# RoPE rework: q/k weight columns reordered at split time, half swap moved to ScalarE, operand duplication moved to the Pool DMA queue

A Trainium2 kernel in Tile, reviewed for correctness before it was run.

## The reference

~~~python
import math
import jax, jax.numpy as jnp
from jax import lax
import numpy as np
D_MODEL = 1024
BATCH = 1
SEQ = 512
DEPTH = 2
CONV_A_WIDTH = 512
CONV_A_KERNEL = 31
CONV_B_WIDTH = 512
CONV_B_KERNEL = 3
N_HEADS = 8
HEAD_DIM = 64
V_HEAD_DIM = 2 * HEAD_DIM
ATTN_QK_WIDTH = N_HEADS * 2 * HEAD_DIM
ATTN_V_WIDTH = N_HEADS * V_HEAD_DIM
Q_BLOCK = 128
ROPE_THETA = 10000.0
N_BRANCHES = 3
D_FF = 4 * D_MODEL
N_ADA = 6
NORM_EPS = 1e-6
IN_SIZES = (2 * CONV_A_WIDTH,
            3 * CONV_B_WIDTH,
            ATTN_QK_WIDTH,
            ATTN_QK_WIDTH,
            ATTN_V_WIDTH,
            N_BRANCHES * D_MODEL)
D_IN_PROJ = sum(IN_SIZES)
IN_SPLITS = tuple(int(s) for s in np.cumsum(IN_SIZES)[:-1])
kernel_name = "hybrid_conv_shortconv_diffattn_block"
def rmsnorm(x, g):
    xf = x.astype(jnp.float32)
    y = xf * lax.rsqrt(jnp.mean(xf * xf, axis=-1, keepdims=True) + NORM_EPS)
    return (y * g.astype(jnp.float32)).astype(x.dtype)
def layernorm(x, g, b):
    xf = x.astype(jnp.float32)
    mu = jnp.mean(xf, axis=-1, keepdims=True)
    var = jnp.mean(jnp.square(xf - mu), axis=-1, keepdims=True)
    y = (xf - mu) * lax.rsqrt(var + NORM_EPS)
    return (y * g.astype(jnp.float32) + b.astype(jnp.float32)).astype(x.dtype)
def modulate(h, shift, scale):
    return h * (1.0 + scale[:, None, :]) + shift[:, None, :]
def causal_depthwise_conv(x, w):
    k = w.shape[0]
    return lax.conv_general_dilated(
        x, w[:, None, :].astype(x.dtype), window_strides=(1,), padding=[(k - 1, 0)],
        dimension_numbers=('NWC', 'WIO', 'NWC'), feature_group_count=x.shape[-1])
def rope_tables(positions, dtype):
    inv_freq = ROPE_THETA ** (-jnp.arange(0, HEAD_DIM, 2, dtype=jnp.float32) / HEAD_DIM)
    ang = positions.astype(jnp.float32)[..., None] * inv_freq
    cos = jnp.cos(ang)[:, :, None, None, :].astype(dtype)
    sin = jnp.sin(ang)[:, :, None, None, :].astype(dtype)
    return cos, sin
def apply_rope(t, cos, sin):
    t1, t2 = jnp.split(t, 2, axis=-1)
    return jnp.concatenate([t1 * cos - t2 * sin, t2 * cos + t1 * sin], axis=-1)
def diff_attention(q, k, v, lam, subln_g, lambda_init):
    bsz, seq = q.shape[0], q.shape[1]
    scale = HEAD_DIM ** -0.5
    outs = []
    for i in range(seq // Q_BLOCK):
        lo, hi = i * Q_BLOCK, (i + 1) * Q_BLOCK
        qb, kb, vb = q[:, lo:hi], k[:, :hi], v[:, :hi]
        s = jnp.einsum('bqhcd,bkhcd->bhcqk', qb, kb).astype(jnp.float32) * scale
        mask = (lo + jnp.arange(Q_BLOCK))[:, None] >= jnp.arange(hi)[None, :]
        p = jax.nn.softmax(jnp.where(mask, s, -jnp.inf), axis=-1)
        a = p[:, :, 0] - lam * p[:, :, 1]
        outs.append(jnp.einsum('bhqk,bkhd->bqhd', a.astype(vb.dtype), vb))
    o = jnp.concatenate(outs, axis=1)
    o = rmsnorm(o, subln_g) * (1.0 - lambda_init)
    return o.reshape(bsz, seq, N_HEADS * V_HEAD_DIM)
def setup_inputs(seed: int = 0) -> dict:
    key = jax.random.key(seed)
    ks = iter(jax.random.split(key, 32))
    f32 = jnp.float32
    def nrm(shape, scale):
        return jax.random.normal(next(ks), shape, f32) * scale
    def gain(shape):
        return 1.0 + nrm(shape, 0.02)
    L, D = DEPTH, D_MODEL
    x = jax.random.normal(next(ks), (BATCH, SEQ, D), f32)
    c = jax.random.normal(next(ks), (BATCH, D), f32)
    offset = jax.random.randint(next(ks), (BATCH, 1), 0, SEQ, dtype=jnp.int32)
    positions = (offset + jnp.arange(SEQ, dtype=jnp.int32)[None, :]).astype(jnp.int32)
    return {
        "x": x,
        "c": c,
        "positions": positions,
        "w_ada": nrm((L, D, N_ADA * D), 0.5 * D ** -0.5),
        "b_ada": nrm((L, N_ADA * D), 0.02),
        "norm_mix_g": gain((L, D)),
        "w_in": nrm((L, D, D_IN_PROJ), D ** -0.5),
        "conv_a_w": nrm((L, CONV_A_KERNEL, CONV_A_WIDTH), CONV_A_KERNEL ** -0.5),
        "conv_a_b": nrm((L, CONV_A_WIDTH), 0.02),
        "ln_a_g": gain((L, CONV_A_WIDTH)),
        "ln_a_b": nrm((L, CONV_A_WIDTH), 0.02),
        "w_a_out": nrm((L, CONV_A_WIDTH, D), CONV_A_WIDTH ** -0.5),
        "conv_b_w": nrm((L, CONV_B_KERNEL, CONV_B_WIDTH), CONV_B_KERNEL ** -0.5),
        "w_b_out": nrm((L, CONV_B_WIDTH, D), CONV_B_WIDTH ** -0.5),
        "lam_q1": nrm((L, HEAD_DIM), 0.1),
        "lam_k1": nrm((L, HEAD_DIM), 0.1),
        "lam_q2": nrm((L, HEAD_DIM), 0.1),
        "lam_k2": nrm((L, HEAD_DIM), 0.1),
        "subln_g": gain((L, V_HEAD_DIM)),
        "w_c_out": nrm((L, ATTN_V_WIDTH, D), ATTN_V_WIDTH ** -0.5),
        "w_out": nrm((L, D, D), D ** -0.5),
        "norm_mlp_g": gain((L, D)),
        "w_ff1": nrm((L, D, D_FF), D ** -0.5),
        "w_ff2": nrm((L, D_FF, D), D_FF ** -0.5),
        "final_g": gain((D,)),
    }
def reference(x, c, positions, w_ada, b_ada, norm_mix_g, w_in, conv_a_w, conv_a_b,
              ln_a_g, ln_a_b, w_a_out, conv_b_w, w_b_out, lam_q1, lam_k1, lam_q2,
              lam_k2, subln_g, w_c_out, w_out, norm_mlp_g, w_ff1, w_ff2, final_g):
    bsz, seq, _ = x.shape
    cos, sin = rope_tables(positions, x.dtype)
    c_act = jax.nn.silu(c)
    for l in range(DEPTH):
        lambda_init = 0.8 - 0.6 * math.exp(-0.3 * l)
        ada = jnp.einsum('bd,de->be', c_act, w_ada[l]) + b_ada[l]
        sh_m, sc_m, g_m, sh_f, sc_f, g_f = jnp.split(ada, N_ADA, axis=-1)
        h = modulate(rmsnorm(x, norm_mix_g[l]), sh_m, sc_m)
        proj = jnp.einsum('bsd,de->bse', h, w_in[l])
        a_in, b_in, q, k, v, gate_pre = jnp.split(proj, IN_SPLITS, axis=-1)
        a = jax.nn.glu(a_in, axis=-1)
        a = causal_depthwise_conv(a, conv_a_w[l]) + conv_a_b[l]
        a = jax.nn.silu(layernorm(a, ln_a_g[l], ln_a_b[l]))
        y_a = jnp.einsum('bsc,cd->bsd', a, w_a_out[l])
        bg, cg, xb = jnp.split(b_in, 3, axis=-1)
        y_b = jnp.einsum('bsc,cd->bsd', bg * causal_depthwise_conv(cg * xb, conv_b_w[l]), w_b_out[l])
        q = apply_rope(q.reshape(bsz, seq, N_HEADS, 2, HEAD_DIM), cos, sin)
        k = apply_rope(k.reshape(bsz, seq, N_HEADS, 2, HEAD_DIM), cos, sin)
        v = v.reshape(bsz, seq, N_HEADS, V_HEAD_DIM)
        lam = (jnp.exp(jnp.sum(lam_q1[l].astype(jnp.float32) * lam_k1[l].astype(jnp.float32)))
               - jnp.exp(jnp.sum(lam_q2[l].astype(jnp.float32) * lam_k2[l].astype(jnp.float32)))
               + lambda_init)
        o = diff_attention(q, k, v, lam, subln_g[l], lambda_init)
        y_c = jnp.einsum('bsc,cd->bsd', o, w_c_out[l])
        g_a, g_b, g_c = jnp.split(jax.nn.sigmoid(gate_pre), N_BRANCHES, axis=-1)
        merged = g_a * y_a + g_b * y_b + g_c * y_c
        x = x + g_m[:, None, :] * jnp.einsum('bsd,de->bse', merged, w_out[l])
        h = modulate(rmsnorm(x, norm_mlp_g[l]), sh_f, sc_f)
        f = jnp.square(jax.nn.relu(jnp.einsum('bsd,df->bsf', h, w_ff1[l])))
        x = x + g_f[:, None, :] * jnp.einsum('bsf,fd->bsd', f, w_ff2[l])
    return rmsnorm(x, final_g)
_drawn_inputs = setup_inputs
def setup_inputs(seed=0):
    import zlib
    import numpy as np
    out = dict(_drawn_inputs(seed))
    spreads = {}
    factors = {'norm_mix_g': 4.813,
     'conv_a_b': 64.0,
     'ln_a_g': 200.0,
     'ln_a_b': 200.0,
     'lam_q1': 3.419,
     'lam_k1': 12.233,
     'lam_q2': 3.21,
     'lam_k2': 4.491,
     'subln_g': 200.0,
     'norm_mlp_g': 21.234,
     'final_g': 25.121}
    for name, (base, spread) in spreads.items():
        noise = np.random.default_rng([zlib.crc32(name.encode()), seed]).standard_normal(out[name].shape)
        drawn = base * np.exp(spread * noise) if base else spread * noise
        out[name] = __import__('jax').numpy.asarray(drawn.astype(out[name].dtype))
    for name, factor in factors.items():
        out[name] = (out[name] * factor).astype(out[name].dtype)
    return out
~~~

## The kernel before

This version passed the check below.

Parts that the change does not touch are left out, as marked.

~~~python
import heapq
import math
from contextlib import ExitStack
import concourse.bass as bass
import concourse.tile as tile
from concourse import mybir
from concourse.masks import make_identity
from concourse._compat import with_exitstack
F32 = mybir.dt.float32
F32R = mybir.dt.float32r
I32 = mybir.dt.int32
AF = mybir.ActivationFunctionType
ALU = mybir.AluOpType
AX = mybir.AxisListType
P = 128
D = 1024
S = 512
L = 2
KD = D // P
NTB = S // P
NH = 8
DFF = 4096
CA_K = 31
CB_K = 3
EPS = 1e-6
NEG = -1.0e30
NF = 3
STEP = 4096
WDELAY = 1
LAM = 2
ON_DVE = ((2, 3), (1, 5), (8, 3), (3, 7))
START = (
    "i0 a0 y1 x1 a1 a2 y0 i1 y2 a3 v0 a4 x2 v7 y3 a5 v5 e0 y4 y7 y6 y5 v3 n h2 d0 r0 h0 l2 z "
    "h3 a6 l0 s0 c0 h1 l3 l1 x6 b t0 q0 m0 e1 d1 h4 x4 h7 l4 h6 e2 r1 l6 p2 p3 s1 a7 c1 p0 t1 "
    "p1 q1 r2 h5 d2 h8 m1 h9 s2 c2 l5 p6 h12 p5 h11 l8 l7 t2 e3 p4 d3 p7 h13 q2 m2 r3 l11 l9 "
    "l12 h10 l10 h14 s3 c3 p8 h15 t3 i2 l14 p11 p9 l15 q3 m3 p10 p12 l13 h16 p13 l16 p14 p15"
)
QSTEP, COMB, AWAIT, PWAIT, PERIOD = 2, 2, 3, 4, 9
CPACE, ADA0, ADA1, APACE = 0.71, 2.36, 2.19, 1.62
ADA_BR = 0
FIRST = 2
RWAIT = 2
RDELAY = (0, 1, 1)
CLOSE_MLP = (
    "P1a0 P0a0 P0a1 R0a P2a0 P2a1 R2a P1a1 S2a R1a S1a S0a P0b0 P0b1 C0a X0 V0a R0b P1b0 B0a "
    "P1b1 U3a U0a P2b0 U2a R1b L0a L3a U1a P2b1 U5a L2a L1a X1 F0a0 F1a0 R2b S0b U4a S1b U7a "
    "S2b C0b U6a L5a L4a V0b L6a F2a0 B0b L7a U1b U0b U3b U2b F1a1 L0b L1b L3b U6b F0a1 L2b "
    "U4b F2a1 U5b F0b0 U7b L4b F1b0 L5b L6b L7b F0b1 F2b0 F1b1 X2 F2b1"
)
CLOSE_MIX = (
    "P1a0 P0a0 P0a1 R0a P2a0 P2a1 R2a P1a1 S2a R1a S1a S0a P0b0 P0b1 C0a X0 V0a R0b P1b0 B0a "
    "P1b1 U3a U0a P2b0 U2a R1b L0a L3a U1a P2b1 U5a L2a L1a X1 F0a0 F1a0 R2b S0b U4a S1b U7a "
    "S2b C0b U6a L5a L4a V0b L6a F2a0 B0b L7a U1b U0b U3b U2b F1a1 L0b L1b L3b U6b F0a1 L2b "
    "U4b F2a1 U5b F0b0 U7b L4b F1b0 L5b L6b L7b F0b1 F2b0 F1b1 X2 F2b1"
)
C_BADA, C_NMIX, C_NMLP, C_CAB, C_LNG, C_LNB, C_CBW, C_SUB, C_FG = 0, 48, 56, 64, 68, 72, 76, 88, 89
NROW = 97
SH_M, SC_M, G_M, SH_F, SC_F, G_F = range(6)
@with_exitstack
def kernel_body(
    ctx: ExitStack,
    tc: tile.TileContext,
    x, c, positions, w_ada, b_ada, norm_mix_g, w_in, conv_a_w, conv_a_b,
    ln_a_g, ln_a_b, w_a_out, conv_b_w, w_b_out, lam_q1, lam_k1, lam_q2,
    lam_k2, subln_g, w_c_out, w_out, norm_mlp_g, w_ff1, w_ff2, final_g,
    rope_c, out,
):
    nc = tc.nc
    V, A, T, G = nc.vector, nc.scalar, nc.tensor, nc.gpsimd
    PS = bass.MemoryType.PSUM
    const = ctx.enter_context(tc.tile_pool(name="const", bufs=1))
    xpool = ctx.enter_context(tc.tile_pool(name="xpool", bufs=1))
    slots = ctx.enter_context(tc.tile_pool(name="slots", bufs=1))
    wraw = ctx.enter_context(tc.tile_pool(name="wraw", bufs=2))
    wpool = ctx.enter_context(tc.tile_pool(name="wpool", bufs=3))
    adap = ctx.enter_context(tc.tile_pool(name="adap", bufs=3))
    small = ctx.enter_context(tc.tile_pool(name="small", bufs=4))
    psum = ctx.enter_context(tc.tile_pool(name="psum", bufs=1, space=PS))
# ... lines 79 to 82 left out
    SLOTS = dict(h=16, qk=16, o=8, v=8, at=5, cv=8, f=7)
    def slot(tag, dt=F32, shape=None):
        return slots.tile(shape or [P, S], dt, tag=tag, name=nm(tag), bufs=SLOTS[tag])
    def ftile(dt=F32, shape=None):
        return slot("f", dt, shape)
    def ps_mm():
        return psum.tile([P, S], F32, tag="mm", name=nm("mm"), bufs=3)
    def ps_s():
        return psum.tile([P, S], F32, tag="s", name=nm("s"), bufs=2)
    def ps_t():
        return psum.tile([P, S], F32, tag="t", name=nm("t"), bufs=3)
    def stile(n, dt=F32):
        return small.tile([P, n], dt, tag="st", name=nm("st"), bufs=24)
# ... lines 96 to 100 left out
    def run_due():
        while tasks and tasks[0][0] <= clock[0]:
            g = heapq.heappop(tasks)[2]
            try:
# ... lines 105 to 124 left out
    ident = const.tile([P, P], F32, name="ident")
    make_identity(nc, ident)
    inv1024 = const.tile([P, 1], F32, name="inv1024")
    V.memset(inv1024, 1.0 / D)
    inv512 = const.tile([P, 1], F32, name="inv512")
    V.memset(inv512, 1.0 / 512)
    ones1 = const.tile([P, 1], F32, name="ones1")
    V.memset(ones1, 1.0)
    nhalf = const.tile([P, 4], F32, name="nhalf")
    V.memset(nhalf, -0.5)
    mask = const.tile([P, S], F32, name="mask")
# ... lines 136 to 140 left out
    prm, caw = {}, {}
    written = set()
    def params(l, eng=None):
        prm[l] = const.tile([P, NROW], F32, name=f"prm{l}")
# ... lines 145 to 158 left out
        )
        for gi, grp in enumerate(groups):
            c0, n = grp[0][0], sum(g[1] for g in grp)
            prow = ftile(F32, [n, P])
            for r0, m_, src in grp:
                G.dma_start(prow[r0 - c0 : r0 - c0 + m_, :], src)
            yield 15
# ... lines 166 to 174 left out
    def taps(l):
        crow = ftile(F32, [CA_K * 4, P])
        G.dma_start(crow, conv_a_w[l].rearrange("k (a p) -> (k a) p", p=P))
        yield 4
# ... lines 179 to 181 left out
        caw[l] = const.tile([P, CA_K * 4], F32, name=f"caw{l}")
        V.tensor_scalar(out=caw[l], in0=pt[:, : CA_K * 4], scalar1=0.5, scalar2=None, op0=ALU.mult)
    lam_init = [0.8 - 0.6 * math.exp(-0.3 * l) for l in range(L)]
    nlam = const.tile([P, 2], F32, name="nlam")
    subg = const.tile([P, 2], F32, name="subg")
    def lambdas():
# ... lines 188 to 194 left out
        V.tensor_reduce(out=ls[0:1, :], in_=lq.rearrange("p l j d -> p (l j) d"), op=ALU.add, axis=AX.X)
        ones = ftile(F32, [1, P])
        V.memset(ones, 1.0)
        yield 1
        A.activation(le[0:1, :], ls[0:1, :], AF.Exp)
        yield 1
        for l in range(L):
            V.scalar_tensor_tensor(
                out=ll[0:1, l : l + 1], in0=le[0:1, 2 * l + 1 : 2 * l + 2], scalar=-lam_init[l],
                in1=le[0:1, 2 * l : 2 * l + 1], op0=ALU.add, op1=ALU.subtract)
        yield 2
        pt = ps_t()
# ... lines 207 to 210 left out
    ada = [const.tile([P, 48], F32, name=f"ada{l}") for l in range(L)]
    gsc = [const.tile([P, 16], F32, name=f"gsc{l}") for l in range(L)]
    cact = const.tile([P, 8], F32, name="cact")
    ada_known = [set() for _ in range(L)]
    def ada_done(l, q, n, sm):
        v = q // 8
        dst = ada[l][:, q : q + n]
        ada_known[l].update(range(q, q + n))
        assert (l, 1 if v == SC_F else 0) in written and (l, 0) in written
        V.tensor_tensor(dst, sm, prm[l][:, C_BADA + q : C_BADA + q + n], op=ALU.add)
        if v in (SC_M, SC_F):
# ... lines 222 to 233 left out
    def ada_task(vs, pace):
        todo = [(l, v, half, k) for l, v in vs for half in range(2) for k in range(8)]
        raw, fetched = [], [0]
        def fetch():
            if fetched[0] == len(todo):
                return
            l, v, half, k = todo[fetched[0]]
            fetched[0] += 1
            r = adap.tile([P, 512], F32, tag="araw", name=nm("araw"))
            nc.sync.dma_start(r, w_ada[l, k * P : k * P + P, v * D + half * 512 : v * D + half * 512 + 512])
            raw.append(r)
        def total(part, l, q):
            yield 1
# ... lines 247 to 258 left out
        for l, v, half, k in todo:
            while hold[0] or not raw:
                yield 1
            r = raw.pop(0)
            if k == 0:
                part = r
# ... lines 265 to 270 left out
            if n:
                yield n
    def wspecs(l):
        s = []
        wi = w_in[l]
        for hp in range(NH // 2):
            s.append(((wi, 2560 + hp * 256, 8), (wi, 3584 + hp * 256, 8)))
            s.append((wi, 4608 + hp * 256, -8))
        for j in range(2):
            s.append((wi, j * 256, 8))
            s.append((wi, 512 + j * 256, 8))
        for j in range(2):
            for base in (1536, 2048, 1024):
                s.append((wi, base + j * 256, 8))
        for br, wb, kk in ((2, w_c_out, 8), (1, w_b_out, 4), (0, w_a_out, 4)):
            for j in range(4):
                s.append(((wi, 5632 + br * 1024 + j * 256, 8), (wb[l], j * 256, kk)))
        for j in range(4):
            s.append((w_out[l], j * 256, 8))
        for ch in range(4):
            last = l == L - 1 and ch == 3
            s += [(w_ff1[l], ch * 1024 + j * 256, 8) for j in range(4)]
            s += [(w_ff2[l][ch * 1024 : (ch + 1) * 1024, :], j * 256, -8 if last else 8) for j in range(4)]
        return s
    specs, chunks = [], []
    for l in range(L):
        for sp in wspecs(l):
            grp = sp if isinstance(sp[0], tuple) else (sp,)
            chunks += [(len(specs) + g, hh) for hh in range(2) for g in range(len(grp))]
            specs += grp
    raws, wready = [], []
    wnext, spare = [0], set()
    def raw_issue():
        if len(raws) < len(specs):
            src, c0, kk = specs[len(raws)]
            raw = wraw.tile([P, 8, 256], F32, tag="raw", name=nm("raw"))
            nc.sync.dma_start(raw[:, : abs(kk), :],
                              src[:, c0 : c0 + 256].rearrange("(k p) e -> p k e", p=P))
            raws.append(raw)
    def w_split(extra=None):
        if wnext[0] >= len(chunks):
            return
        n, hh = chunks[wnext[0]]
        wnext[0] += 1
        raw, kk = raws[n], specs[n][2]
        if kk < 0:
            shape, rs = [P, 4, 256], raw[:, 4 * hh : 4 * hh + 4, :]
            n_k = 4
        else:
            shape, rs = [P, 8, P], raw[:, :kk, hh * P : (hh + 1) * P]
            n_k = kk
        if extra:
            half = [P, n_k // 2] + shape[2:]
            his = [slot(extra, F32R, half) for _ in range(2)]
            parts = [(hf, rs[:, i * half[1] : (i + 1) * half[1], :]) for i, hf in enumerate(his)]
        else:
            hi = wpool.tile(shape, F32R, tag="wh", name=nm("wh"))
            parts = [(hi[:, :n_k, :], rs)]
        for h_, r_ in parts:
            A.copy(h_, r_)
        yield 1
        if extra:
            los = [slot(extra, F32R, half) for _ in range(2)]
        else:
            lo = wpool.tile(shape, F32R, tag="wl", name=nm("wl"))
            los = [lo[:, :n_k, :]]
        for l_, (h_, r_) in zip(los, parts):
            V.tensor_tensor(l_, r_, h_.bitcast(F32), op=ALU.subtract)
        wready.append(([h_[:, k, :] for h_, _ in parts for k in range(n_k // len(parts))],
                       [l_[:, k, :] for l_ in los for k in range(n_k // len(parts))], extra))
        if hh == 1:
            raw_issue()
    def getw():
        return wready.pop(0)
    def release(w, d=WDELAY):
        if w[2] is None or w[2] in spare:
            spawn(w_split(w[2]), d)
    PASSES = ((0, 0), (0, 1), (1, 0))
    def proj(ps, w, act, t0=0, t1=S, k0=0, k1=None):
        kk = len(w[0])
        k1 = kk if k1 is None else k1
        for k in range(k0, k1):
            for i, (a, b) in enumerate(PASSES):
                mm(ps[:, t0:t1], w[a][k], act[k][b][:, t0:t1],
                   k == 0 and i == 0, k == kk - 1 and i == 2, t1 - t0)
    def product(act, evac, *args):
        w = getw()
        pp = ps_mm()
        proj(pp, w, act)
        release(w)
        spawn(evac(pp, *args))
        run_due()
# ... lines 363 to 366 left out
    def colsum(tiles, w, t0=0, t1=S):
        n = (t1 - t0) // P
        pt = ps_t()
        for b in range(n):
            for i, tl in enumerate(tiles):
                T.matmul(pt[:, b : b + 1], tl[:, t0 + b * P : t0 + (b + 1) * P], w,
                         start=i == 0, stop=i == len(tiles) - 1)
        return pt
    def bcast(col, n):
# ... lines 376 to 383 left out
    def split(src, res, tags=("qk", "qk")):
        hi = slot(tags[0], F32R)
        A.copy(hi, src)
        yield 1
        lo = slot(tags[1], F32R)
        V.tensor_tensor(lo, src, hi.bitcast(F32), op=ALU.subtract)
        res.append((hi, lo))
    xT = [xpool.tile([P, S], F32, name=f"xT{k}") for k in range(KD)]
    def modulate(l, f, rb, hh, ks, t0=0, t1=S):
# ... lines 393 to 396 left out
        for k in list(ks) + [None]:
            if k is not None:
                u[k] = ftile()
                V.scalar_tensor_tensor(
                    out=u[k][:, :n], in0=xT[k][:, t0:t1], scalar=gsc[l][:, f * 8 + k : f * 8 + k + 1],
                    in1=rb[:, :n], op0=ALU.mult, op1=ALU.mult)
                A.activation(hh[k][0][:, t0:t1], u[k][:, :n], AF.Identity,
                             bias=ada[l][:, sv + k : sv + k + 1])
            if len(u) > (1 if k is not None else 0):
                j = min(u)
                V.scalar_tensor_tensor(
                    out=hh[j][1][:, t0:t1], in0=u.pop(j)[:, :n], scalar=ada[l][:, sv + j : sv + j + 1],
                    in1=hh[j][0][:, t0:t1].bitcast(F32), op0=ALU.add, op1=ALU.subtract)
    def new_h():
        return [(slot("h", F32R), slot("h", F32R)) for _ in range(KD)]
# ... lines 412 to 414 left out
    def sumsq(e, acc, t0, t1):
        if e == 0:
            A.activation(acc[:, t0:t1], xT[e][:, t0:t1], AF.Square)
            return
        sq = ftile()
        A.activation(sq[:, t0:t1], xT[e][:, t0:t1], AF.Square)
        yield 1
        V.tensor_tensor(acc[:, t0:t1], acc[:, t0:t1], sq[:, t0:t1], op=ALU.add)
    def closing(lg, v, act, l, f, evac):
# ... lines 424 to 427 left out
        def out(pp, e):
            resid(e, g, pp)
            yield 3
            yield from sumsq(e, acc, 0, S)
        spare.update(("cv", "at"))
        spawn(w_split("cv"), WDELAY)
        spawn(w_split("at"), WDELAY + 4)
# ... lines 435 to 451 left out
        def high(k, ab):
            t = t0[ab]
            u[k] = ftile()
            V.scalar_tensor_tensor(
                out=u[k][:, :256], in0=xT[k][:, t : t + 256], scalar=gsc[l][:, f * 8 + k : f * 8 + k + 1],
# ... lines 457 to 459 left out
        def low(k, ab):
            t = t0[ab]
            V.scalar_tensor_tensor(
                out=h[k][1][:, t : t + 256], in0=u.pop(k)[:, :256], scalar=ada[l][:, sv + k : sv + k + 1],
                in1=h[k][0][:, t : t + 256].bitcast(F32), op0=ALU.add, op1=ALU.subtract)
        def follow(i, ab, half):
            if i == len(w1):
                w1.append(getw())
                pp.append(ps_mm() if i == 2 else ps_s())
            proj(pp[i], w1[i], h, t0[ab], t0[ab] + 256, 4 * half, 4 * half + 4)
            if ab == "b" and half:
                release(w1[i])
                spawn(evac(pp[i], i))
# ... lines 473 to 478 left out
        units = dict(
            P=lambda i, ab, half: proj(pps[i], we[i], act, t0[ab], t0[ab] + 256, 4 * half, 4 * half + 4),
            R=resid_half,
            S=lambda i, ab: next(sq[i, ab], None),
            C=lambda i, ab: col.update({ab: colsum([acc], inv1024, t0[ab], t0[ab] + 256)}),
            V=lambda i, ab: rstd_half(ab),
            B=lambda i, ab: rb.update({ab: bcast(col[ab], 2)}),
            U=high, L=low, F=follow, X=done,
# ... lines 487 to 497 left out
    def ending_prepare(g):
        assert (0, 1) in written
        for j in range(2):
            for n, src in ((0, g), (1, prm[0][:, C_FG : C_FG + 8])):
# ... lines 502 to 506 left out
                rows[n].append(slot("at"))
                A.copy(rows[n][j], pt)
                yield 1
        for b in range(NTB):
            for j in range(2):
# ... lines 512 to 516 left out
                t = slot("cv")
                A.copy(t, pt)
                xn.append(t)
                yield 2
    rows, xn = ([], []), []
    def ending(act):
# ... lines 523 to 526 left out
        def scale0(b, y):
            A.activation(xn[2 * b], xn[2 * b], AF.Copy, scale=y)
            nc.sync.dma_start(o2[b * P : (b + 1) * P, 0:512], xn[2 * b])
        def scale1(b, y):
            V.tensor_scalar(out=xn[2 * b + 1], in0=xn[2 * b + 1], scalar1=y[:, 0:1], scalar2=None,
                            op0=ALU.mult)
            nc.sync.dma_start(o2[b * P : (b + 1) * P, 512:1024], xn[2 * b + 1])
        def last(b, j, pp):
            cs = slice(j % 2 * 256, j % 2 * 256 + 256)
            xt = xn[2 * b + j // 2][:, cs]
            t, t2 = ftile(), ftile()
            V.tensor_tensor(t[:, :256], pp[:, :256], rows[0][j // 2][:, cs], op=ALU.mult)
            V.tensor_tensor(t[:, 256:], xt, t[:, :256], op=ALU.add)
# ... lines 540 to 559 left out
        def some(pp, b, half, w):
            for k in range(4):
                for i, (x_, y_) in enumerate(PASSES):
                    mm(pp[:, :256], act[4 * half + k][x_][:, b * P : (b + 1) * P], w[y_][k],
                       half == 0 and k == 0 and i == 0, half == 1 and k == 3 and i == 2, 256)
        def bank():
            nb[0] += 1
            return ps_mm() if nb[0] % 5 < 3 else ps_s()
        for j in range(3):
            w = getw()
            pps = [bank() for _ in range(NTB)]
            for b in range(NTB):
                some(pps[b], b, 0, w)
            release(w)
            w = getw()
            for b in range(NTB):
                some(pps[b], b, 1, w)
                last(b, j, pps[b])
            release(w)
        w = [getw(), getw()]
        for b in range(NTB):
            pp = bank()
            for half in range(2):
                some(pp, b, half, w[half])
            last(b, 3, pp)
    cos_t = const.tile([P, S], F32, name="cos_t")
    sin_t = const.tile([P, S], F32, name="sin_t")
    def rope(pp, res, j):
        t, sw = ftile(), ftile()
        A.copy(t, pp)
        for q in range(4):
            nc.sync.dma_start(sw[32 * q : 32 * q + 32, :], t[32 * (q ^ 1) : 32 * (q ^ 1) + 32, :])
        yield 1
        u = ftile()
        V.tensor_tensor(u, t, cos_t, op=ALU.mult)
        yield 2
        V.tensor_tensor(sw, sw, sin_t, op=ALU.mult)
        V.tensor_tensor(u, u, sw, op=ALU.add)
        yield 1
        d0, d1 = slot("qk", F32R), slot("qk", F32R)
        A.copy(d0, u)
        A.copy(d1[64:, :], u[64:, :])
        yield 1
        if j % 2 == 0:
            e0, e1 = slot("qk", F32R), slot("qk", F32R)
            V.tensor_tensor(e0, u, d0.bitcast(F32), op=ALU.subtract)
            V.tensor_tensor(e1[64:, :], u[64:, :], d1[64:, :].bitcast(F32), op=ALU.subtract)
            moves = ((d0, d0, d1, d1), (e0, e0, e1, e1))
            parts = (d0, d1, e0, e1)
        else:
            lo = u.bitcast(F32R)
            V.tensor_tensor(lo, u, d0.bitcast(F32), op=ALU.subtract)
            moves = ((d0, u, d1, u),)
            parts = (d0, d1)
        for a0, b0, a1, b1 in moves:
            nc.sync.dma_start(a0[64:, :].bitcast(F32), b0[:64, :].bitcast(F32))
            nc.sync.dma_start(a1[:64, :].bitcast(F32), b1[64:, :].bitcast(F32))
        yield RWAIT
        res.append(parts)
    def values(pp, res):
        yield from split(pp, res, ("v", "v"))
    def softmax(l, i, sps, l0, a):
        n = (i + 1) * P
        yield 1
        nb = stile(2)
        p = []
        for cc in range(2):
            pp = slot("cv")
            V.tensor_tensor_reduce(
                out=pp[:, :n], in0=sps[cc][:, :n], in1=mask[:, S - n :], op0=ALU.add,
                op1=ALU.min, scale=-0.125, scalar=3.0e38, accum_out=nb[:, cc : cc + 1])
            p.append(pp)
        yield 1
        s1 = stile(1)
        for cc in range(2):
            A.activation(p[cc][:, :n], p[cc][:, :n], AF.Exp, bias=nb[:, cc : cc + 1],
                         scale=-1.0, accum_out=l0[:, i : i + 1] if cc == 0 else s1)
        yield COMB
        r = stile(1)
        assert "lam" in written
        V.reciprocal(r, s1)
# ... lines 641 to 644 left out
        a.append(p[0])
    def weights_t(pt, n, hi, lo):
        yield 1
        A.copy(hi[:, :n], pt[:, :n])
        yield 1
        V.tensor_tensor(lo[:, :n], pt[:, :n], hi[:, :n].bitcast(F32), op=ALU.subtract)
    def attend(l, hd, q, k, v, res):
        a = []
# ... lines 653 to 664 left out
        for js in ((0,), (1, 3), (2,)):
            pt = ps_t()
            off = 0
            hi, lo = slot("at", F32R) if js[0] < 2 else None, slot("at", F32R)
            w2 = 2 * P
            if js[0] == 2:
                hi, lo = lo[:, :w2], lo[:, w2:]
            for j in js:
                w = S - j * P
                for i in range(j, NTB):
                    T.transpose(pt[:, off + (i - j) * P : off + (i - j + 1) * P],
                                a[i][:, j * P : (j + 1) * P], ident)
                tiles[j] = (hi[:, off : off + w], lo[:, off : off + w])
                off += w
            spawn(weights_t(pt, off, hi, lo))
            yield 1
        yield PWAIT
        po = ps_t()
        for j in range(NTB):
            for i, (x_, y_) in enumerate(PASSES):
                c0 = j % 2 * 256 + hd % 2 * P
                T.matmul(po[:, j * P :], v[j // 2][x_][:, c0 : c0 + P], tiles[j][y_],
                         start=j == 0 and i == 0, stop=j == NTB - 1 and i == 2)
        yield 1
        of = slot("o")
        A.copy(of, po)
        yield 1
        pt = ps_t()
# ... lines 693 to 712 left out
    def mixer(l, h, qk, nfirst):
# ... lines 714 to 716 left out
        def heads():
            for hd in range(NH):
                while len(pairs) <= hd // 2 or len(pairs[hd // 2][0]) < hd % 2 * 2 + 2:
                    yield 1
                if hd == 0 and FIRST:
                    yield FIRST
                qk, v2 = pairs[hd // 2]
# ... lines 724 to 726 left out
        for hp in range(NH // 2):
# ... lines 728 to 734 left out
            for bb in range(2):
                pp = ps_mm()
                for b in range(2):
                    ts_ = slice((2 * bb + b) * P, (2 * bb + b + 1) * P)
                    for k in range(KD):
                        for i, (x_, y_) in enumerate(PASSES):
                            mm(pp[:, b * 256 : b * 256 + 256], h[k][x_][:, ts_],
                               wv[k // 4][y_][k % 4],
                               k == 0 and i == 0, k == KD - 1 and i == 2, 256)
                spawn(values(pp, v2))
            release(wv[0])
# ... lines 746 to 753 left out
        def conv():
            assert (l, 1) in written
            pc = pacer(lambda: pace["conv"])
            for j in range(4):
                while len(glu) <= j:
                    yield 1
                ac = cv[j] = slot("cv")
                for s in range(CA_K):
                    kk = CA_K - 1 - s
                    wk = caw[l][:, kk * 4 + j : kk * 4 + j + 1]
                    if s == 0:
                        V.tensor_scalar(out=ac, in0=glu[j], scalar1=wk,
# ... lines 766 to 774 left out
        def conv_norm():
            tot = ftile()
            V.tensor_tensor(tot, cv[0], cv[1], op=ALU.add)
            yield 1
# ... lines 779 to 784 left out
            yield 3
            lacc = ftile()
            for j in range(4):
                V.tensor_tensor(cv[j], cv[j], mb, op=ALU.subtract)
# ... lines 789 to 816 left out
        def keep(pp, res):
            t = ftile()
            A.copy(t, pp)
            res.append(t)
            return
# ... lines 822 to 837 left out
        def short_in(pp, cg, i, acs):
            jj = len(acs)
            assert (l, 1) in written
            V.tensor_tensor(cg[i], cg[i], pp, op=ALU.mult)
            yield 1
            ac = ftile()
            V.tensor_scalar(out=ac, in0=cg[i],
                            scalar1=prm[l][:, C_CBW + 8 + jj : C_CBW + 9 + jj],
                            scalar2=None, op0=ALU.mult)
            for s in (1, 2):
                kk = CB_K - 1 - s
                V.scalar_tensor_tensor(
                    out=ac[:, s:], in0=cg[i][:, : S - s],
                    scalar=prm[l][:, C_CBW + kk * 4 + jj : C_CBW + kk * 4 + jj + 1],
                    in1=ac[:, s:], op0=ALU.mult, op1=ALU.add)
            acs.append(ac)
# ... lines 854 to 868 left out
        def gate(pp, br, e, tg):
            t = slot("at") if br == 0 and e < 5 else ftile()
            A.activation(t, pp, AF.Tanh, scale=0.5)
            tg.append(t)
# ... lines 873 to 886 left out
        for br, act in enumerate((oo, yb, ya)):
            hold[0] = False
            if br == ADA_BR and l == 0:
                spawn(ada_task([(0, v) for v in (G_M, SH_F, SC_F, G_F)] +
                               [(1, v) for v in (SC_M, SH_M, G_M, SH_F, SC_F, G_F)], lambda: pace["ada"]))
# ... lines 892 to 897 left out
    def relu2(pp, f, tags):
        r = ftile()
        A.activation(r, pp, AF.Relu)
        A.activation(r, r, AF.Square)
# ... lines 902 to 904 left out
    def mlp(l, h, f, nfirst):
# ... lines 906 to 911 left out
        for ch in range(4):
            if ch:
                f = []
            if ch == 3 and l == L - 1:
                spawn(ending_prepare(g), 1)
            for j in range(nfirst if ch == 0 else 0, 8):
# ... lines 918 to 925 left out
    ctx.enter_context(tc.manual_schedule(engines={
        mybir.EngineType.PE, mybir.EngineType.Activation, mybir.EngineType.DVE,
        mybir.EngineType.Pool, mybir.EngineType.SP}))
    crow = ftile(F32, [8, P])
    A.dma_start(crow, c.rearrange("b (a p) -> (b a) p", p=P))
    rc = const.tile([P, 2], F32, name="rc")
    A.dma_start(rc, rope_c)
    posi = slot("at", I32)
    nc.sync.dma_start(posi, positions.to_broadcast([P, S]))
    prm_task = params(0)
    next(prm_task)
    x2 = x.rearrange("b s d -> (b s) d")
    xin = [None] * 8
    for hh in range(2):
        for i in range(NTB):
            t = xin[2 * i + hh] = slot("cv")
            nc.sync.dma_start(t, x2[i * P : (i + 1) * P, hh * 512 : (hh + 1) * 512])
    stage = iter(["qk"] * 16 + ["o"] * 8 + ["v"] * 8)
    def fetch(v, qt):
        res = []
        for j in range(4):
            r = slot(next(stage), F32, [P, 2, 256])
            nc.sync.dma_start(r, w_ada[0, 256 * j : 256 * j + 256, v * D + qt * 256 : v * D + qt * 256 + 256]
                              .rearrange("(k p) e -> p k e", p=P))
            res.append(r)
        return res
    raws += [wraw.tile([P, 8, 256], F32, tag="raw", name=nm("raw")) for _ in range(2)]
    quarters = []
    for qt in range(4):
        quarters.append((fetch(SC_M, qt), fetch(SH_M, qt)))
        for raw, (src, c0, _) in zip(raws, specs):
            nc.sync.dma_start(raw[:, 2 * qt : 2 * qt + 2, :],
                              src[256 * qt : 256 * qt + 256, c0 : c0 + 256].rearrange("(k p) e -> p k e", p=P))
    pt = ps_t()
# ... lines 960 to 964 left out
    ang, n_ = slot("at"), slot("at")
    C1 = 6.28125
    C2 = 0.0019350051879882812
    C3 = 2.0 * math.pi - C1 - C2
    MAGIC = 12582912.0
    PI = 3.1415925
    def angles():
        V.tensor_copy(ang, posi)
        V.tensor_scalar(out=ang, in0=ang, scalar1=rc[:, 0:1], scalar2=None, op0=ALU.mult)
        yield
        V.tensor_scalar(out=n_, in0=ang, scalar1=1.0 / (2 * math.pi), scalar2=MAGIC,
                        op0=ALU.mult, op1=ALU.add)
        V.tensor_scalar(out=n_, in0=n_, scalar1=-MAGIC, scalar2=None, op0=ALU.add)
        for cc in (C1, C2, C3):
            yield
            V.scalar_tensor_tensor(out=ang, in0=n_, scalar=-cc, in1=ang, op0=ALU.mult, op1=ALU.add)
        yield
        V.tensor_scalar(out=n_, in0=ang, scalar1=0.5 * math.pi, scalar2=-2.0 * math.pi,
                        op0=ALU.is_gt, op1=ALU.mult)
        V.scalar_tensor_tensor(out=n_, in0=ang, scalar=0.5 * math.pi, in1=n_, op0=ALU.add, op1=ALU.add)
        yield
        for t in (ang, n_):
            V.tensor_scalar(out=t, in0=t, scalar1=PI, scalar2=-PI, op0=ALU.min, op1=ALU.max)
        yield
        A.activation(sin_t, ang, AF.Sin, scale=rc[:, 1:2])
        A.activation(cos_t, n_, AF.Sin)
    h = new_h()
    parts = [adap.tile([P, 512], F32, tag="araw", name=nm("part")) for _ in range(2)]
    def part(qt, v):
        return parts[qt % 2][:, v * 256 : v * 256 + 256]
    def partial(qt, vs):
        for k in range(8):
            for v in vs:
                k0 = 8 - ON_DVE[qt][v]
                if k < k0:
                    continue
                r = quarters[qt][v][k // 2][:, k % 2, :]
                if k == k0:
                    V.tensor_scalar(out=part(qt, v), in0=r, scalar1=cact[:, k : k + 1],
                                    scalar2=None, op0=ALU.mult)
                else:
                    V.scalar_tensor_tensor(out=part(qt, v), in0=r, scalar=cact[:, k : k + 1],
                                           in1=part(qt, v), op0=ALU.mult, op1=ALU.add)
    def rows_of(qt, v, pt):
        n = 8 - ON_DVE[qt][v]
        for k in range(n):
            T.matmul(pt[:, v * 256 : v * 256 + 256], cact[:, k : k + 1].to_broadcast([P, P]),
                     quarters[qt][v][k // 2][:, k % 2, :], start=k == 0, stop=k == 7)
        if n < 8:
            T.matmul(pt[:, v * 256 : v * 256 + 256], ones1.to_broadcast([P, P]), part(qt, v),
                     start=n == 0, stop=True)
    def turn(row):
        pt = ps_t()
        for a in range(4):
# ... lines 1019 to 1024 left out
    def x_turned(k, eng):
# ... lines 1026 to 1029 left out
        if eng is A:
            A.copy(xT[k], pt)
        else:
            V.tensor_copy(xT[k], pt)
    ssx = stile(8)
    def square(j):
        sq = ftile()
        A.activation(sq, xin[j], AF.Square, accum_out=ssx[:, j : j + 1])
    def warm(n):
# ... lines 1039 to 1048 left out
    box = {}
    ang_task, lam_task = angles(), lambdas()
    w_parts = []
    for i in range(4):
        if i < 3:
            both = [[wpool.tile([P, 8, P], F32R, tag=t, name=nm(t))] for t in ("wh", "wl")]
        else:
            both = [[slot("cv", F32R, [P, 4, P]) for _ in range(2)] for _ in range(2)]
        w_parts.append(both)
        w1.append([[tl[:, k, :] for tl in tiles for k in range(8 // len(tiles))] for tiles in both]
                  + ["cv" if i == 3 else None])
    wnext[0] = 4
    def w_quarter(n, j):
        qt, tiles = n // 4, w_parts[n % 4][j]
        k = 2 * qt % (8 // len(tiles))
        return tiles[2 * qt * len(tiles) // 8][:, k : k + 2, :]
    def raw_quarter(n):
        qt, i = n // 4, n % 4
        return raws[i % 2][:, 2 * qt : 2 * qt + 2, i // 2 * P : i // 2 * P + P]
    def high(n):
        if n == 16:
            w_tasks.append(w_split("cv"))
            next(w_tasks[0])
        else:
            A.copy(w_quarter(n, 0), raw_quarter(n))
    def low(n):
        if n == 16:
            next(w_tasks[0], None)
        else:
            V.tensor_tensor(w_quarter(n, 1), raw_quarter(n), w_quarter(n, 0).bitcast(F32), op=ALU.subtract)
            if n // 4 == 3 and n % 4 > 1:
                raw_issue()
    def first_product(qt, i):
        if qt == 0:
            first[i] = ps_mm() if i in (0, 3) else ps_s()
        if qt == 3 and i == 0:
            clock[2] = 0
            spawn(prm_task, 2)
            spawn(lam_task, LAM)
        proj(first[i], w1[i], h, 0, S, 2 * qt, 2 * qt + 2)
        if qt == 3:
            release(w1[i])
            spawn(rope(first[i], qk, i))
            run_due()
    def rows_scale(qt):
        q_rows[qt] = ps_t()
        rows_of(qt, 0, q_rows[qt])
    def rows_copy(qt):
        row = ftile()
        A.copy(row, q_rows[qt])
        q_rows[qt] = row
    units = dict(
        x=lambda k: x_turned(k, A),
        v=lambda k: x_turned(k, V),
# ... lines 1103 to 1105 left out
        a=lambda _: next(ang_task, None),
        b=lambda _: box.update(rb=bcast(box["y0"], 4)),
        e=lambda qt: partial(qt, (0,)),
        d=lambda qt: partial(qt, (1,)),
# ... lines 1110 to 1112 left out
        c=rows_copy,
        t=lambda qt: q_cols.update({qt: turn(q_rows[qt])}),
        q=lambda qt: quarter_done(qt, q_cols[qt]),
        m=lambda qt: modulate(0, 0, box["rb"], h, (2 * qt, 2 * qt + 1)),
# ... lines 1117 to 1139 left out
_INS = ['x', 'c', 'positions', 'w_ada', 'b_ada', 'norm_mix_g', 'w_in', 'conv_a_w', 'conv_a_b',
        'ln_a_g', 'ln_a_b', 'w_a_out', 'conv_b_w', 'w_b_out', 'lam_q1', 'lam_k1', 'lam_q2',
        'lam_k2', 'subln_g', 'w_c_out', 'w_out', 'norm_mlp_g', 'w_ff1', 'w_ff2', 'final_g']
_OUTS = [((1, 512, 1024), 'float32')]
def kernel(**inputs):
# ... lines 1145 to 1151 left out
    for name in _INS:
        a = _np.ascontiguousarray(inputs[name])
        arrays[f"in_{name}_dram"] = a
        args.append(nc.dram_tensor(f"in_{name}_dram", a.shape, _mybir.dt.from_np(a.dtype), kind="ExternalInput").ap())
    inv_freq = 10000.0 ** (-_np.arange(0, 64, 2, dtype=_np.float64) / 64)
    rope_c = _np.stack([_np.tile(inv_freq, 4), _np.tile(_np.repeat([-1.0, 1.0], 32), 2)], 1).astype(_np.float32)
    arrays["rope_c_dram"] = _np.ascontiguousarray(rope_c)
    args.append(nc.dram_tensor("rope_c_dram", rope_c.shape, _mybir.dt.float32, kind="ExternalInput").ap())
    for i, (shape, dtype) in enumerate(_OUTS):
        dt = _mybir.dt.from_np(_np.dtype(dtype))
        args.append(nc.dram_tensor(f"out_{i}_dram", shape, dt, kind="ExternalOutput").ap())
    with _tile.TileContext(nc) as tc:
        kernel_body(tc, *args)
    r = _run(nc, [arrays], core_ids=[0])
    got = tuple(r.results[0][f"out_{i}_dram"] for i in range(len(_OUTS)))
    return got[0]
~~~

## The change

The change removes the four SBUF-to-SBUF DMAs that swapped the RoPE halves. The q and k weight columns are reordered from (component, half, freq) to (half, component, freq) while they are split into high and low parts. The two RoPE halves then sit on partitions 0–63 and 64–127 of the projection, and two ScalarE copies out of PSUM do the swap while VectorE multiplies the PSUM result by cosine directly. The sign column of `rc` and the row moves that build the stacked q/k operands follow the new layout, and those moves go out from the GpSimd queue.

~~~diff
--- before.py
+++ after.py
@@ -38,9 +38,9 @@
 QSTEP, COMB, AWAIT, PWAIT, PERIOD = 2, 2, 3, 4, 9
 CPACE, ADA0, ADA1, APACE = 0.71, 2.36, 2.19, 1.62
 ADA_BR = 0
 FIRST = 2
-RWAIT = 2
+RWAIT = 3
 RDELAY = (0, 1, 1)
 CLOSE_MLP = (
     "P1a0 P0a0 P0a1 R0a P2a0 P2a1 R2a P1a1 S2a R1a S1a S0a P0b0 P0b1 C0a X0 V0a R0b P1b0 B0a "
     "P1b1 U3a U0a P2b0 U2a R1b L0a L3a U1a P2b1 U5a L2a L1a X1 F0a0 F1a0 R2b S0b U4a S1b U7a "
@@ -291,12 +291,14 @@
             last = l == L - 1 and ch == 3
             s += [(w_ff1[l], ch * 1024 + j * 256, 8) for j in range(4)]
             s += [(w_ff2[l][ch * 1024 : (ch + 1) * 1024, :], j * 256, -8 if last else 8) for j in range(4)]
         return s
-    specs, chunks = [], []
+    specs, chunks, turned = [], [], set()
     for l in range(L):
         for sp in wspecs(l):
             grp = sp if isinstance(sp[0], tuple) else (sp,)
+            if len(grp) > 1 and grp[0][1] in range(2560, 3584):
+                turned.update(range(len(specs), len(specs) + 2))
             chunks += [(len(specs) + g, hh) for hh in range(2) for g in range(len(grp))]
             specs += grp
     raws, wready = [], []
     wnext, spare = [0], set()
@@ -306,8 +308,20 @@
             raw = wraw.tile([P, 8, 256], F32, tag="raw", name=nm("raw"))
             nc.sync.dma_start(raw[:, : abs(kk), :],
                               src[:, c0 : c0 + 256].rearrange("(k p) e -> p k e", p=P))
             raws.append(raw)
+    def by_half(w):
+        v = w.rearrange("p k (c s f) -> p k s c f", c=2, s=2)
+        return [v[:, :, i] for i in range(2)]
+    def by_part(w):
+        v = w.rearrange("p k (s c f) -> p k s c f", c=2, s=2)
+        return [v[:, :, i] for i in range(2)]
+    def turn_high(hi, raw):
+        for a, b in zip(by_part(hi), by_half(raw)):
+            A.copy(a, b)
+    def turn_low(lo, raw, hi):
+        for a, b, c_ in zip(by_part(lo), by_half(raw), by_part(hi.bitcast(F32))):
+            V.tensor_tensor(a, b, c_, op=ALU.subtract)
     def w_split(extra=None):
         if wnext[0] >= len(chunks):
             return
         n, hh = chunks[wnext[0]]
@@ -325,18 +339,25 @@
             parts = [(hf, rs[:, i * half[1] : (i + 1) * half[1], :]) for i, hf in enumerate(his)]
         else:
             hi = wpool.tile(shape, F32R, tag="wh", name=nm("wh"))
             parts = [(hi[:, :n_k, :], rs)]
+        turn = kk > 0 and n in turned
         for h_, r_ in parts:
-            A.copy(h_, r_)
+            if turn:
+                turn_high(h_, r_)
+            else:
+                A.copy(h_, r_)
         yield 1
         if extra:
             los = [slot(extra, F32R, half) for _ in range(2)]
         else:
             lo = wpool.tile(shape, F32R, tag="wl", name=nm("wl"))
             los = [lo[:, :n_k, :]]
         for l_, (h_, r_) in zip(los, parts):
-            V.tensor_tensor(l_, r_, h_.bitcast(F32), op=ALU.subtract)
+            if turn:
+                turn_low(l_, r_, h_)
+            else:
+                V.tensor_tensor(l_, r_, h_.bitcast(F32), op=ALU.subtract)
         wready.append(([h_[:, k, :] for h_, _ in parts for k in range(n_k // len(parts))],
                        [l_[:, k, :] for l_ in los for k in range(n_k // len(parts))], extra))
         if hh == 1:
             raw_issue()
@@ -584,37 +605,35 @@
             last(b, 3, pp)
     cos_t = const.tile([P, S], F32, name="cos_t")
     sin_t = const.tile([P, S], F32, name="sin_t")
     def rope(pp, res, j):
-        t, sw = ftile(), ftile()
-        A.copy(t, pp)
-        for q in range(4):
-            nc.sync.dma_start(sw[32 * q : 32 * q + 32, :], t[32 * (q ^ 1) : 32 * (q ^ 1) + 32, :])
-        yield 1
-        u = ftile()
-        V.tensor_tensor(u, t, cos_t, op=ALU.mult)
-        yield 2
+        sw, u = ftile(), ftile()
+        A.copy(sw[:64, :], pp[64:, :])
+        A.copy(sw[64:, :], pp[:64, :])
+        V.tensor_tensor(u, pp, cos_t, op=ALU.mult)
+        yield 1
         V.tensor_tensor(sw, sw, sin_t, op=ALU.mult)
         V.tensor_tensor(u, u, sw, op=ALU.add)
         yield 1
         d0, d1 = slot("qk", F32R), slot("qk", F32R)
         A.copy(d0, u)
-        A.copy(d1[64:, :], u[64:, :])
+        A.copy(d1, u)
         yield 1
         if j % 2 == 0:
             e0, e1 = slot("qk", F32R), slot("qk", F32R)
             V.tensor_tensor(e0, u, d0.bitcast(F32), op=ALU.subtract)
-            V.tensor_tensor(e1[64:, :], u[64:, :], d1[64:, :].bitcast(F32), op=ALU.subtract)
+            V.tensor_tensor(e1, u, d1.bitcast(F32), op=ALU.subtract)
             moves = ((d0, d0, d1, d1), (e0, e0, e1, e1))
             parts = (d0, d1, e0, e1)
         else:
             lo = u.bitcast(F32R)
             V.tensor_tensor(lo, u, d0.bitcast(F32), op=ALU.subtract)
             moves = ((d0, u, d1, u),)
             parts = (d0, d1)
         for a0, b0, a1, b1 in moves:
-            nc.sync.dma_start(a0[64:, :].bitcast(F32), b0[:64, :].bitcast(F32))
-            nc.sync.dma_start(a1[:64, :].bitcast(F32), b1[64:, :].bitcast(F32))
+            for r in (0, 64):
+                G.dma_start(a0[r + 32 : r + 64, :].bitcast(F32), b0[r : r + 32, :].bitcast(F32))
+                G.dma_start(a1[r : r + 32, :].bitcast(F32), b1[r + 32 : r + 64, :].bitcast(F32))
         yield RWAIT
         res.append(parts)
     def values(pp, res):
         yield from split(pp, res, ("v", "v"))
@@ -985,8 +1004,10 @@
         yield
         for t in (ang, n_):
             V.tensor_scalar(out=t, in0=t, scalar1=PI, scalar2=-PI, op0=ALU.min, op1=ALU.max)
         yield
+        V.memset(rc[:64, 1:2], -1.0)
+        V.memset(rc[64:, 1:2], 1.0)
         A.activation(sin_t, ang, AF.Sin, scale=rc[:, 1:2])
         A.activation(cos_t, n_, AF.Sin)
     h = new_h()
     parts = [adap.tile([P, 512], F32, tag="araw", name=nm("part")) for _ in range(2)]
@@ -1069,14 +1090,14 @@
         if n == 16:
             w_tasks.append(w_split("cv"))
             next(w_tasks[0])
         else:
-            A.copy(w_quarter(n, 0), raw_quarter(n))
+            turn_high(w_quarter(n, 0), raw_quarter(n))
     def low(n):
         if n == 16:
             next(w_tasks[0], None)
         else:
-            V.tensor_tensor(w_quarter(n, 1), raw_quarter(n), w_quarter(n, 0).bitcast(F32), op=ALU.subtract)
+            turn_low(w_quarter(n, 1), raw_quarter(n), w_quarter(n, 0))
             if n // 4 == 3 and n % 4 > 1:
                 raw_issue()
     def first_product(qt, i):
         if qt == 0:
~~~

## The check

The check is the build for the chip, then a run in the instruction-level simulator with its race detector on. The run must end, and the outputs must be finite and agree with the reference within bounds. The ways it can end:

A. it passes
B. a data race: two accesses to the same memory (SBUF, PSUM or DRAM) that nothing orders, a PSUM bank conflict among them
C. a semaphore race: a wait that different increments can meet, or an increment or clear that is not ordered with a wait and can change what the wait sees
D. deadlock or hang: instructions wait on each other for ever, whether the build finds the cycle, the simulator stops, or the run times out
E. NaN or inf turns up in an output or on the way
F. wrong values: finite, but they differ from the reference by more than the check allows
G. a read of memory that was never written or still holds another tile's data, or an access out of bounds
H. the build refuses the kernel: no space, an operand or instruction that the hardware rules do not allow, or a check of the builder such as low-precision accumulation
I. the chip stops the program with an error

## The review, before the run

**Layout.** A head's 128 raw columns are c·64 + s·32 + f. `by_half` reads them as s, c, f and `by_part` writes them as s·64 + c·32 + f. A projection row is therefore p = s·64 + c·32 + f.
- Frequency still follows p mod 32, which matches `_np.tile(inv_freq, 4)`.
- The sign must be −1 below row 64 and +1 above. The two `V.memset(rc...)` calls set this just before the `Sin` activation reads `rc[:, 1:2]`. They come after the `rc` DMA in program order, on a tracked tile.
- For p < 64 the result is t1·cos − t2·sin, and for p ≥ 64 it is t2·cos + t1·sin. Both are right.

**Which weights are turned.** Only groups with more than one entry and a first column in `range(2560, 3584)` qualify. The gate groups start at 5632 or above, and v is a single entry with kk = −8. `len(specs)` is read before `specs += grp`, so both layers are covered. The opening path turns chunks 0–3, which are q, k, q, k. Chunk 4 goes through `w_split`, where it is v and is not turned.

**Stacked operands.** Component 0 sits on rows 0–31 and 64–95, component 1 on the rest.
- The moves give q `d0` = [h0s0, h0s0, h0s1, h0s1] and k `d0` = [h0s0, l0s0, h0s1, l0s1].
- k `d1` = [l1s0, h1s0, l1s1, h1s1].
- Contracting all 128 rows gives the same high and low products as before. Duplicating `e0` and `e1` only makes sense if attention uses full height.
- `d1` and `e1` are now written in full, so nothing unwritten is read.

**Write-after-read.** `e0` and `e1` read `d0` and `d1` before the DMAs overwrite rows. For k, `lo` overwrites `u` after both ScalarE copies have read it. Each DMA's source and destination rows are disjoint, even within one tile. All of these are tracked tile accesses. Both sides are bitcast to F32, so no DMA casts.

**PSUM.** ScalarE (twice) and VectorE now read the same bank of `pp`. The Trainium skill's "PSUM — Partial Sum Buffer" page says read against read also collides. The tile framework serialises same-bank pairs of two engines within a tensor, so VectorE waits for the copies. `tensor_tensor` has only one PSUM input. The copies shift partitions between 0 and 64, both quadrant starts. The remaining two-SBUF-input VectorE operations start at partition 0.

**Access patterns.** Turned operands have three free dimensions (k, c, f). That fits the three 3-D patterns of `tensor_tensor`, since partitions come from dim 0 alone ("SBUF — State Buffer" in the Trainium skill).

**Slots, tag f (7).** `rope` now takes two tiles instead of three and frees `sw` after one step. Pressure falls, including beside `prow` on the Pool queue.

**Slots, tag qk (16): least trusted.**
- Each head uses 4 + 2 tiles. They are first written 2 steps after the product instead of 4, while `res.append` moves only from step 7 to step 6. The margin shrinks by one step.
- With 24 matmuls of 512 columns and STEP 4096, a product takes 3 steps. Taking the clock at p12 as zero, the second pair's last k product ends near 21 and writes `d0` near 23. By then heads 1 and 2 plus head 3's q hold 6 + 6 + 4 = 16 slots.
- Head 1's last scores are traced near 24. ScalarE would stall until PE reaches them.
- PE needs the two `s` banks, which the `tensor_tensor_reduce` traced near 23 frees. The VectorE work ahead of it appears to depend on ScalarE work issued before the stall.
- This is a stall rather than a cycle. The old margin was about zero by the same count. The hidden lines of `attend` keep this from being certain.

**Order.** Every `rope` has the same total of yields, so q and k still append in order.

**Numerics.** The same products are summed in a different row order, with the same high/low split.

Chances: A 75, B 4, C 1, D 8, E 1, F 5, G 2, H 3, I 1.
Forecast: A.

## The result

The version passed the check. It also gave the right result on a Trainium2 chip.

## An earlier try

An earlier version of this change deadlocked:

~~~text
DeadlockException: Deadlock detected!
Tile raw319_1495 (needed by I-1496, InstDMACopy from kernel.py::309) is waiting for a slot of tag 'raw' of pool 'wraw' (bufs=2); all of that tag's slots are held by raw197_966, raw232_1110.
Tile qk264_1234 (needed by I-1236, InstTensorCopy from kernel.py::610) is waiting for a slot of tag 'qk' of pool 'slots' (bufs=16); all of that tag's slots are held by qk160_749, qk161_750, qk162_771, qk163_772, qk164_783, qk165_784, qk198_968, qk199_969, qk201_982, qk202_983, qk215_1040, qk216_1041, qk233_1112, qk234_1113, qk243_1142, qk244_1143.
Tile s271_1288 (needed by I-1290, InstMatmult from kernel.py::670) is waiting for a slot of tag 's' of pool 'psum' (bufs=2); all of that tag's slots are held by s257_1214, s258_1215.
If the tiles on a line above must be live at the same time, raise bufs= for their tag or give some of them another tag.
  line 1177, in kernel: with _tile.TileContext(nc) as tc:
~~~

From that version to this one:

~~~diff
--- before.py
+++ after.py
@@ -33,19 +33,19 @@
     "i0 a0 y1 x1 a1 a2 y0 i1 y2 a3 v0 a4 x2 v7 y3 a5 v5 e0 y4 y7 y6 y5 v3 n h2 d0 r0 h0 l2 z "
     "h3 a6 l0 s0 c0 h1 l3 l1 x6 b t0 q0 m0 e1 d1 h4 x4 h7 l4 h6 e2 r1 l6 p2 p3 s1 a7 c1 p0 t1 "
     "p1 q1 r2 h5 d2 h8 m1 h9 s2 c2 l5 p6 h12 p5 h11 l8 l7 t2 e3 p4 d3 p7 h13 q2 m2 r3 l11 l9 "
     "l12 h10 l10 h14 s3 c3 p8 h15 t3 i2 l14 p11 p9 l15 q3 m3 p10 p12 l13 h16 p13 l16 p14 p15"
 )
 QSTEP, COMB, AWAIT, PWAIT, PERIOD = 2, 2, 3, 4, 9
 CPACE, ADA0, ADA1, APACE = 0.71, 2.36, 2.19, 1.62
 ADA_BR = 0
 FIRST = 2
-RWAIT = 4
+RWAIT = 3
 RDELAY = (0, 1, 1)
 CLOSE_MLP = (
     "P1a0 P0a0 P0a1 R0a P2a0 P2a1 R2a P1a1 S2a R1a S1a S0a P0b0 P0b1 C0a X0 V0a R0b P1b0 B0a "
     "P1b1 U3a U0a P2b0 U2a R1b L0a L3a U1a P2b1 U5a L2a L1a X1 F0a0 F1a0 R2b S0b U4a S1b U7a "
     "S2b C0b U6a L5a L4a V0b L6a F2a0 B0b L7a U1b U0b U3b U2b F1a1 L0b L1b L3b U6b F0a1 L2b "
     "U4b F2a1 U5b F0b0 U7b L4b F1b0 L5b L6b L7b F0b1 F2b0 F1b1 X2 F2b1"
 )
 CLOSE_MIX = (
     "P1a0 P0a0 P0a1 R0a P2a0 P2a1 R2a P1a1 S2a R1a S1a S0a P0b0 P0b1 C0a X0 V0a R0b P1b0 B0a "
@@ -304,21 +304,29 @@
     wnext, spare = [0], set()
     def raw_issue():
         if len(raws) < len(specs):
             src, c0, kk = specs[len(raws)]
             raw = wraw.tile([P, 8, 256], F32, tag="raw", name=nm("raw"))
             nc.sync.dma_start(raw[:, : abs(kk), :],
                               src[:, c0 : c0 + 256].rearrange("(k p) e -> p k e", p=P))
             raws.append(raw)
     def by_half(w):
-        return w.rearrange("p k (c s f) -> p k s c f", c=2, s=2)
+        v = w.rearrange("p k (c s f) -> p k s c f", c=2, s=2)
+        return [v[:, :, i] for i in range(2)]
     def by_part(w):
-        return w.rearrange("p k (s c f) -> p k s c f", c=2, s=2)
+        v = w.rearrange("p k (s c f) -> p k s c f", c=2, s=2)
+        return [v[:, :, i] for i in range(2)]
+    def turn_high(hi, raw):
+        for a, b in zip(by_part(hi), by_half(raw)):
+            A.copy(a, b)
+    def turn_low(lo, raw, hi):
+        for a, b, c_ in zip(by_part(lo), by_half(raw), by_part(hi.bitcast(F32))):
+            V.tensor_tensor(a, b, c_, op=ALU.subtract)
     def w_split(extra=None):
         if wnext[0] >= len(chunks):
             return
         n, hh = chunks[wnext[0]]
         wnext[0] += 1
         raw, kk = raws[n], specs[n][2]
         if kk < 0:
             shape, rs = [P, 4, 256], raw[:, 4 * hh : 4 * hh + 4, :]
             n_k = 4
@@ -329,30 +337,30 @@
             half = [P, n_k // 2] + shape[2:]
             his = [slot(extra, F32R, half) for _ in range(2)]
             parts = [(hf, rs[:, i * half[1] : (i + 1) * half[1], :]) for i, hf in enumerate(his)]
         else:
             hi = wpool.tile(shape, F32R, tag="wh", name=nm("wh"))
             parts = [(hi[:, :n_k, :], rs)]
         turn = kk > 0 and n in turned
         for h_, r_ in parts:
             if turn:
-                A.copy(by_part(h_), by_half(r_))
+                turn_high(h_, r_)
             else:
                 A.copy(h_, r_)
         yield 1
         if extra:
             los = [slot(extra, F32R, half) for _ in range(2)]
         else:
             lo = wpool.tile(shape, F32R, tag="wl", name=nm("wl"))
             los = [lo[:, :n_k, :]]
         for l_, (h_, r_) in zip(los, parts):
             if turn:
-                V.tensor_tensor(by_part(l_), by_half(r_), by_part(h_.bitcast(F32)), op=ALU.subtract)
+                turn_low(l_, r_, h_)
             else:
                 V.tensor_tensor(l_, r_, h_.bitcast(F32), op=ALU.subtract)
         wready.append(([h_[:, k, :] for h_, _ in parts for k in range(n_k // len(parts))],
                        [l_[:, k, :] for l_ in los for k in range(n_k // len(parts))], extra))
         if hh == 1:
             raw_issue()
     def getw():
         return wready.pop(0)
     def release(w, d=WDELAY):
@@ -1077,25 +1085,24 @@
         return tiles[2 * qt * len(tiles) // 8][:, k : k + 2, :]
     def raw_quarter(n):
         qt, i = n // 4, n % 4
         return raws[i % 2][:, 2 * qt : 2 * qt + 2, i // 2 * P : i // 2 * P + P]
     def high(n):
         if n == 16:
             w_tasks.append(w_split("cv"))
             next(w_tasks[0])
         else:
-            A.copy(by_part(w_quarter(n, 0)), by_half(raw_quarter(n)))
+            turn_high(w_quarter(n, 0), raw_quarter(n))
     def low(n):
         if n == 16:
             next(w_tasks[0], None)
         else:
-            V.tensor_tensor(by_part(w_quarter(n, 1)), by_half(raw_quarter(n)),
-                            by_part(w_quarter(n, 0).bitcast(F32)), op=ALU.subtract)
+            turn_low(w_quarter(n, 1), raw_quarter(n), w_quarter(n, 0))
             if n // 4 == 3 and n % 4 > 1:
                 raw_issue()
     def first_product(qt, i):
         if qt == 0:
             first[i] = ps_mm() if i in (0, 3) else ps_s()
         if qt == 3 and i == 0:
             clock[2] = 0
             spawn(prm_task, 2)
             spawn(lam_task, LAM)
~~~

## Which parts matter

Each of these was run through the same check:

- the change without its part at lines 588 to 601 (from `t, sw = ftile(), ftile()`) of the kernel before: read memory that it had not written, or went out of bounds ("RuntimeError: Attempt to read data for sbuf tensor qk157_767 (id: 162) accessed memory that's potentially conflicting with /   - qk15_146 (line 85, id: 45)")
- the change without its part at lines 606 to 616 (from `V.tensor_tensor(e1[64:, :], u[64:, :], d1[64:, :].bitcast(F32), op=ALU`) of the kernel before: gave wrong values ("output 0 (1, 512, 1024): relative error 9.457e-01 (under 2e-2 is asked for); farthest at (0, 181, 767): 79.31388854980469 for -137.65811157226562")
- the change without its part at lines 989 to 1078 (from `A.activation(sin_t, ang, AF.Sin, scale=rc[:, 1:2])`) of the kernel before: gave wrong values ("output 0 (1, 512, 1024): relative error 9.267e-01 (under 2e-2 is asked for); farthest at (0, 476, 266): -134.29290771484375 for 92.98800659179688")

## Why

**Slots of tag `qk` (16): the riskiest place, and the earlier try decides it.** The deadlock message lists sixteen holders, `qk160_749` to `qk244_1143`. They come in groups of 6, 6 and 4, which fits `rope`: four tiles for q (`d0, d1, e0, e1`) and two for k.

In code order by the printed numbers, all sixteen holders come first, then `s257_1214` and `s258_1215`. Next comes I-1236, which wants `qk264_1234`, then I-1290, which wants `s271_1288`, and last I-1496, which wants `raw319_1495`.

By the diff's line numbers, kernel.py::610 is `A.copy(d0, u)`, and kernel.py::670 falls in the left-out lines of `attend`. I-1236 therefore waits for older `qk` tiles to be let go. I-1290, which stands after it, waits for the two `s` banks, whose holders stand before I-1236.

A possible link closing the cycle is VectorE work that needs `d0`, directly or through ScalarE work queued behind that copy, and stands ahead of the reduction that frees those banks. The message does not print that link. The `raw` line looks like a consequence.

Counting yields in `rope` from its start:

| Version | `d0` first written | `res.append` | Result |
|---|---|---|---|
| kernel before | 4 | 7 | passes |
| earlier try, `RWAIT = 4` | 2 | 7 | deadlock |
| this version, `RWAIT = 3` | 2 | 6 | passes |
| without lines 588–601 | 4 | 8 | built, then failed in the simulator |

The three versions with a gap of at most 4 got past the slot check, and the one with a gap of 5 did not. A new `rope` takes its slots early, and `res.append` lets the heads that free slots go on. `RWAIT = 3` is thus the probable cure, and the one step more in the earlier try the probable slip. The cured version also split each turning copy and subtraction into two instructions. Neither edit was run alone.

**Full writes of `d1` and `e1`.** `A.copy(d1, u)` replaces a copy of rows 64 and up. The new moves read `b1[r + 32 : r + 64, :]` with `r` = 0 and 64, and `V.tensor_tensor(e1, u, d1.bitcast(F32), op=ALU.subtract)` reads every row. With lines 588–601 left as before, rows 0–63 of `d1` were not written before these reads. The simulator refused a read of `qk157_767` as conflicting with `qk15_146`, an older tile of the tag.

**Row moves.** With projection row s·64 + c·32 + f, component 0 lies on rows 0–31 and 64–95. `a0` takes rows 32–63 and 96–127 from those, and `a1` takes rows 0–31 and 64–95 from component 1. Source and destination rows are disjoint, so moves within one tile do not touch each other's rows. With the old 64-row moves, and the old half-height subtraction into `e1` put back in the same run, the values were wrong (9.457e-01).

**Sign and the opening weights.** The swap by 64 rows needs −1 below row 64 and +1 above, which `V.memset(rc[:64, 1:2], -1.0)` and its partner give ahead of the `Sin` activation. The first four chunks bypass `w_split`, so `high` and `low` must call `turn_high` and `turn_low` too. Leaving out both gave wrong values (9.267e-01). Either one alone: not run.

**PSUM.** ScalarE reads `pp` twice and VectorE once. The Trainium skill's "PSUM — Partial Sum Buffer" page counts read against read on one bank and quadrant as a collision. The code has no explicit ordering there. Tile keeps accesses of two engines to one bank of a tensor apart.

**Not settled.** The exact `qk` margin, the closing link of the cycle, and whether the earlier try's unsplit copies (four free dimensions) would have passed the build are all not run.

## On a chip

The printed result says that this version also gave the right values on a Trainium2 chip, so that run leaves no wrong result to explain. The place to look at for the chip is the bank of `pp`, which ScalarE and VectorE both read: by the page named under PSUM above, the chip does not arbitrate a collision, and colliding reads mostly return wrong data. The check counts a PSUM bank conflict as a data race and reported none. No timing figure for the chip is shown.

## The review in hindsight

The forecast was right, and the place named as least trusted was the one where the earlier try broke. The deciding step was the count "6 + 6 + 4 = 16 slots" together with "first written 2 steps after the product instead of 4, while `res.append` moves only from step 7 to step 6". The deadlock message shows holders in the same 6, 6 and 4 pattern.

One statement there held for this version but is weaker than it reads. "This is a stall rather than a cycle" rested on VectorE work that "appears" independent of the stalled ScalarE copy. The earlier try, with the append one step later, did close a cycle through the same tags `qk` and `s`, so that independence cannot be assumed for other step counts. For a k product, which the 6, 6 and 4 pattern makes the waiting one, `V.tensor_tensor(lo, u, d0.bitcast(F32), op=ALU.subtract)` depends directly on the copy into `d0`.

"The old margin was about zero by the same count" does not conflict with the runs. A version with `d0` at step 4 and the append at step 8, one step tighter than the kernel before and with the same gap as this version, still built, which agrees with a stall rather than a cycle at that gap.

The layout argument was sound: the rows for sign, moves and the opening weights were each worked out. The runs with old moves, and with old sign and opening weights, gave wrong values, and the run with the old start of `rope` read unwritten bytes, so the review checked the right places.

## What to carry to other kernels

When a producer takes slots of a shared tag earlier, count the steps from its first write to the point that lets the consumers go on; here one step in `RWAIT` went with the difference between a deadlock and a pass. When a data layout is permuted, list every place that encodes the old order (sign tables, row moves, paths that bypass the common loader): leaving some of them behind gave finite, wrong values. When a partial write becomes a full read, check that the rest of the tile is written, since a reused slot still holds another tile's bytes.
